# A change to a kernel

A Trainium2 kernel in raw Bass. Each change is traced through the code before it is run; then its result is given, and at the end why.

## The inputs

From the reference program:

~~~python
D_MODEL = 1024
BATCH = 1
SEQ = 512
DEPTH = 2
GRID_W = 64
CTX_LEN = 256
NA_HEADS = 6
NA_DIM = 64
NA_WIN_ROWS = 8
NA_WIN_COLS = 16
MLA_HEADS = 4
MLA_Q_RANK = 256
MLA_KV_RANK = 128
MLA_NOPE = 128
MLA_ROPE = 64
MLA_V = 128
MLA_BLOCK = 128
SWA_HEADS = 6
SWA_KV_HEADS = 2
SWA_DIM = 64
SWA_WINDOW = 128
SWA_BLOCK = 128
N_EXPERTS = 16
EXPERT_FF = 1024
CAPACITY_FACTOR = 2
N_BRANCH = 3
ROPE_BASE = 10000.0
EPS = 1e-6
NA_W = NA_HEADS * NA_DIM
MLA_QK = MLA_NOPE + MLA_ROPE
MLA_W = MLA_HEADS * MLA_V
SWA_W = SWA_HEADS * SWA_DIM
SWA_KV_W = SWA_KV_HEADS * SWA_DIM
IN_SPLITS = (NA_W, NA_W, NA_W, MLA_Q_RANK, MLA_KV_RANK, MLA_ROPE, SWA_W, SWA_KV_W, SWA_KV_W, N_BRANCH * D_MODEL)
D_IN = sum(IN_SPLITS)
kernel_name = 'hybrid_na_mla_swa_ecmoe_dit'
_drawn_inputs = setup_inputs
def setup_inputs(seed: int = 0) -> dict:
    key = jax.random.key(seed)
    ks = jax.random.split(key, 32)
    L, D = DEPTH, D_MODEL
    def nrm(k, shape, scale):
        return jax.random.normal(k, shape, jnp.float32) * scale
    def gain(k, shape):
        return 1.0 + 0.1 * jax.random.normal(k, shape, jnp.float32)
    return {
        'x': nrm(ks[0], (BATCH, SEQ, D), 1.0),
        'c': nrm(ks[1], (BATCH, D), 1.0),
        'ctx': nrm(ks[2], (BATCH, CTX_LEN, D), 1.0),
        'c_ctx': nrm(ks[3], (D,), 1.0),
        'norm1_g': gain(ks[4], (L, D)),
        'norm2_g': gain(ks[5], (L, D)),
        'w_ada': nrm(ks[6], (L, D, 6 * D), 0.5 * D ** -0.5),
        'b_ada': nrm(ks[7], (L, 6 * D), 0.01),
        'w_in': nrm(ks[8], (L, D, D_IN), D ** -0.5),
        'na_q_g': gain(ks[9], (L, NA_DIM)),
        'na_k_g': gain(ks[10], (L, NA_DIM)),
        'na_rpb': nrm(ks[11], (L, NA_HEADS, 2 * NA_WIN_ROWS - 1, 2 * NA_WIN_COLS - 1), 0.5),
        'mla_q_norm': gain(ks[12], (L, MLA_Q_RANK)),
        'mla_w_uq': nrm(ks[13], (L, MLA_Q_RANK, MLA_HEADS * MLA_QK), MLA_Q_RANK ** -0.5),
        'mla_kv_norm': gain(ks[14], (L, MLA_KV_RANK)),
        'mla_w_ukv': nrm(ks[15], (L, MLA_KV_RANK, MLA_HEADS * (MLA_NOPE + MLA_V)), MLA_KV_RANK ** -0.5),
        'mla_q_g': gain(ks[16], (L, MLA_QK)),
        'mla_k_g': gain(ks[17], (L, MLA_QK)),
        'swa_q_g': gain(ks[18], (L, SWA_DIM)),
        'swa_k_g': gain(ks[19], (L, SWA_DIM)),
        'swa_sink': nrm(ks[20], (L, SWA_HEADS), 0.5),
        'w_na_o': nrm(ks[21], (L, NA_W, D), NA_W ** -0.5),
        'w_mla_o': nrm(ks[22], (L, MLA_W, D), MLA_W ** -0.5),
        'w_swa_o': nrm(ks[23], (L, SWA_W, D), SWA_W ** -0.5),
        'w_o': nrm(ks[24], (L, D, D), D ** -0.5),
        'router': nrm(ks[25], (L, D, N_EXPERTS), D ** -0.5),
        'w_gate': nrm(ks[26], (L, N_EXPERTS, D, EXPERT_FF), D ** -0.5),
        'w_up': nrm(ks[27], (L, N_EXPERTS, D, EXPERT_FF), D ** -0.5),
        'w_down': nrm(ks[28], (L, N_EXPERTS, EXPERT_FF, D), EXPERT_FF ** -0.5),
    }
def setup_inputs(seed=0):
    import zlib
    import numpy as np
    out = dict(_drawn_inputs(seed))
    spreads = {}
    factors = {'norm1_g': 6.546,
     'b_ada': 6.248,
     'na_q_g': 8.0,
     'na_k_g': 8.0,
     'na_rpb': 6.832,
     'mla_q_norm': 8.0,
     'mla_kv_norm': 8.0,
     'mla_q_g': 8.0,
     'mla_k_g': 8.0,
     'swa_q_g': 8.0,
     'swa_k_g': 8.0,
     'swa_sink': 8.0}
    for name, (base, spread) in spreads.items():
        noise = np.random.default_rng([zlib.crc32(name.encode()), seed]).standard_normal(out[name].shape)
        drawn = base * np.exp(spread * noise) if base else spread * noise
        out[name] = __import__('jax').numpy.asarray(drawn.astype(out[name].dtype))
    for name, factor in factors.items():
        out[name] = (out[name] * factor).astype(out[name].dtype)
    return out
~~~

## The kernel

This version passes the check below. Parts that the changes do not touch are left out, as marked.

~~~python
from contextlib import ExitStack
import numpy as np
import concourse.bass as bass
from concourse import mybir
F32, F32R = mybir.dt.float32, mybir.dt.float32r
ALU = mybir.AluOpType
ACT = mybir.ActivationFunctionType
AX = mybir.AxisListType
ds = bass.ds
P = 128
GRID_W = 64
NA_HEADS, NA_DIM, NA_WIN_COLS = 6, 64, 16
MLA_HEADS, MLA_Q_RANK, MLA_KV_RANK, MLA_NOPE, MLA_ROPE, MLA_V = 4, 256, 128, 128, 64, 128
MLA_QK = MLA_NOPE + MLA_ROPE
SWA_HEADS, SWA_KV_HEADS, SWA_DIM, SWA_WINDOW = 6, 2, 64, 128
# ... lines 16 to 26 left out
C_SV = C_SK + SWA_KV_HEADS * SWA_DIM
C_GL = C_SV + SWA_KV_HEADS * SWA_DIM
GROUPS = [(C_NAQ, NA_W, False), (C_NAK, NA_W, True), (C_NAV, NA_W, True),
# ... lines 30 to 32 left out
    def __init__(self, eng, sem, base=0):
        self.eng, self.sem, self.base, self.n = eng, sem, base, 0
# ... lines 35 to 38 left out
def constants(S, L):
# ... lines 40 to 52 left out
    c0 = np.clip(col - NA_WIN_COLS // 2, 0, GRID_W - NA_WIN_COLS)
# ... lines 54 to 62 left out
def build(nc, x, c, ctx, c_ctx, norm1_g, norm2_g, w_ada, b_ada, w_in, na_q_g, na_k_g, na_rpb,
          mla_q_norm, mla_w_uq, mla_kv_norm, mla_w_ukv, mla_q_g, mla_k_g, swa_q_g, swa_k_g, swa_sink,
          w_na_o, w_mla_o, w_swa_o, w_o, router, w_gate, w_up, w_down, out, dbg=None, stop=None):
    _, S, D = x.shape
    L = ctx.shape[1]
    DEPTH = w_in.shape[0]
    T = S + L
    NT, NL = T // P, S // P
    KD = D // P
    NM = 6 * KD
    KL, KC = CAPACITY_FACTOR * S // N_EXPERTS, CAPACITY_FACTOR * L // N_EXPERTS
# ... lines 74 to 85 left out
    def sem(stack, name):
        nsem[0] += 1
        stack.sems.append(nc.alloc_semaphore(f"{name}_{nsem[0]}"))
        return stack.sems[-1]
    def sb(stack, name, shape, dtype=F32):
        nsem[0] += 1
        return stack.enter_context(nc.sbuf_tensor(f"{name}_{nsem[0]}", shape, dtype))
# ... lines 93 to 95 left out
    RPBW = 2 * GRID_W - 1
    rpb_pad = nc.dram_tensor("rpb_padded", [DEPTH, GRID_W, NA_HEADS * 15, RPBW], F32, kind="Internal").ap()
    with top:
# ... lines 99 to 107 left out
        ps = top.enter_context(nc.psum_tensor("ps", [P, 8, 512], F32))
        def streams(ctx_too):
            return [(0, 0, S), (1, S, L)][:1 + ctx_too]
        def finish(name):
            return stop == name
        def setup():
            with Scope() as st:
                rows = sb(st, "rows", [P, NT, D])
# ... lines 116 to 120 left out
                def _(sp):
                    sp.dma_start(ident[:], const["ident"]).then_inc(cl, 16)
                    sp.dma_start(crow[0:KD, :], c.rearrange("b (k p) -> (b k) p", p=P)).then_inc(cl, 16)
                    sp.dma_start(crow[KD:2 * KD, :], c_ctx.rearrange("(k p) -> k p", p=P)).then_inc(cl, 16)
                    sp.dma_start(rows[:, 0:NL, :], x[0].rearrange("(t p) d -> p t d", p=P)).then_inc(loaded, 16)
                    sp.dma_start(rows[:, NL:NT, :], ctx[0].rearrange("(t p) d -> p t d", p=P)).then_inc(loaded, 16)
                    sp.dma_start(cos[:].rearrange("p a b -> p (a b)"), const["cos"]).then_inc(cl, 16)
                    sp.dma_start(sin[:].rearrange("p a b -> p (a b)"), const["sin"]).then_inc(cl, 16)
                    sp.wait_ge(cl, 80)
                @block.gpsimd
                def _(pool):
                    nc.gpsimd.memset(ones[:], 1.0).then_inc(ready, 1)
# ... lines 133 to 147 left out
                def _(dve):
                    for k in range(KD):
                        dve.wait_ge(turned, 2 * k + 2)
                        nc.vector.tensor_copy(xT[:, k, 0:S], ps[:, 2 * (k % 2), 0:S]).then_inc(kept_v, 1)
                @block.scalar
                def _(act):
                    act.wait_ge(turned, 1)
                    nc.scalar.activation(cT[:].rearrange("p s k -> p (s k)"), ps[:, 7, 0:2 * KD], ACT.Silu)
                    for k in range(KD):
                        act.wait_ge(turned, 2 * k + 3)
                        nc.scalar.copy(xT[:, k, S:T], ps[:, 2 * (k % 2) + 1, 0:L]).then_inc(kept_a, 1)
        def modulation(l):
            NB = 6 * D // 512
            with Scope() as st:
# ... lines 162 to 164 left out
                wl = [sem(st, f"w_ada_loaded{s}") for s in range(2)]
                vl, mm_done, row_done = sem(st, "vec_loaded"), sem(st, "mod_mm"), sem(st, "mod_row")
# ... lines 167 to 170 left out
                def _(sp):
                    sp.dma_start(vrow[0:NM, :], b_ada[l].rearrange("(k p) -> k p", p=P)).then_inc(vl, 16)
                    sp.dma_start(vrow[NM:NM + KD, :], norm1_g[l].rearrange("(k p) -> k p", p=P)).then_inc(vl, 16)
                    sp.dma_start(vrow[NM + KD:, :], norm2_g[l].rearrange("(k p) -> k p", p=P)).then_inc(vl, 16)
                    for s in range(2):
                        sp.dma_start(wbuf[s][:], wv[:, :, s * 512:(s + 1) * 512]).then_inc(wl[s], 16)
                    with sp.Fori(0, NB // 2 - 1) as i:
                        for s in range(2):
                            sp.wait_ge(mm_done, 2 * i + s + 1)
                            sp.dma_start(wbuf[s][:], wv[:, :, ds((2 * i + s + 2) * 512, 512)]).then_inc(wl[s], 16)
                @block.tensor
                def _(pe):
                    pe.wait_ge(vl, 48)
                    nc.tensor.transpose(ps[:, 4, 0:NM + 2 * KD], vrow[:], ident[0:NM + 2 * KD, 0:NM + 2 * KD]).then_inc(vt, 1)
                    with pe.Fori(0, NB // 2) as i:
                        for s in range(2):
                            pe.wait_ge(wl[s], 16 * i + 16)
# ... lines 188 to 191 left out
                            mm.then_inc(mm_done, 1)
# ... lines 193 to 199 left out
                def _(dve):
# ... lines 201 to 205 left out
                    with dve.Fori(0, NB // 2) as i:
                        for s in range(2):
                            dve.wait_ge(mm_done, 2 * i + s + 1)
# ... lines 209 to 225 left out
        def norm(n, hT, ctx_too, ahead=None):
            W = T if ctx_too else S
            with Scope() as st:
# ... lines 229 to 235 left out
                def _(sp):
                    if ahead:
                        ahead(sp)
                @block.scalar
                def _(act):
                    for k in range(KD):
                        if k >= 2:
                            act.wait_ge(summed, k - 1)
                        nc.scalar.activation(sq[k % 2][:], xT[:, k, 0:W], ACT.Square).then_inc(squared, 1)
# ... lines 245 to 253 left out
                def _(pe):
                    for k in range(KD):
                        pe.wait_ge(squared, k + 1)
                        for s, t0, m in streams(ctx_too):
                            mm = nc.tensor.matmul(ps[:, s, 0:m], ones[:], sq[k % 2][:, t0:t0 + m],
                                                  start=(k == 0), stop=(k == KD - 1))
                        mm.then_inc(summed, 1)
                @block.vector
                def _(dve):
                    dve.wait_ge(summed, KD)
                    for s, t0, m in streams(ctx_too):
                        last = nc.vector.tensor_scalar(rs[:, t0:t0 + m], ps[:, s, 0:m], 1.0 / D, EPS, ALU.mult, ALU.add)
# ... lines 266 to 269 left out
                    for k in range(KD):
                        if k >= 2:
                            dve.wait_ge(done, k - 1)
                        nc.vector.tensor_tensor(tmp[k % 2][:], xT[:, k, 0:W], rs[:], ALU.mult).then_inc(scaled, 1)
        def projection(l, hT, proj, last_layer):
            NK, SLOTS = 2, 2
            with Scope() as st:
                h_hi, h_lo = (sb(st, f"h_{q}", [P, KD, T], F32R) for q in ("hi", "lo"))
                wbuf = [sb(st, f"w_in{s}", [P, NK, 448]) for s in range(SLOTS)]
                w_hi, w_lo = ([sb(st, f"w_in_{q}{s}", [P, NK, 448], F32R) for s in range(SLOTS)] for q in ("hi", "lo"))
                zrow = sb(st, "rpb_rows", [NA_HEADS * 15, DEPTH, RPBW]) if l == 0 else None
                zeroed, padded = sem(st, "rpb_zeroed"), sem(st, "rpb_padded")
                wl = [sem(st, f"w_in_loaded{s}") for s in range(SLOTS)]
                h_hi_made, h_lo_made, w_hi_made, w_lo_made = (sem(st, q) for q in ("h_hi", "h_lo", "w_in_hi", "w_in_lo"))
                multiplied, finished = sem(st, "proj_multiplied"), sem(st, "proj_finished")
                kept = [sem(st, "proj_kept_dve"), sem(st, "proj_kept_act")]
                block = st.enter_context(nc.Block())
                wv = w_in[l].rearrange("(k p) n -> p k n", p=P)
                work = [(g, t) for g in range(len(GROUPS)) for t in range(NT if not last_layer or GROUPS[g][2] else NL)]
                done_by = [sum(w[0] < g for w in work) for g in range(len(GROUPS) + 1)]
                UG = KD // NK
                N = UG * len(GROUPS)
                def unit_done(eng, n):
                    g, u = n // UG, n % UG
                    if u == UG - 1:
                        eng.wait_ge(finished, done_by[g + 1])
                    else:
                        eng.wait_ge(multiplied, g * (UG - 1) + u + 1)
# ... lines 298 to 315 stand in the diff
                    if l == 0:
                        nc.gpsimd.memset(zrow[:], 0.0).then_inc(zeroed, 1)
                @block.tensor
                def _(pe):
                    for n in range(N):
                        g, u = n // UG, n % UG
                        w = GROUPS[g][1]
                        if g == 0:
                            pe.wait_ge(h_hi_made, NK * (u + 1))
                            pe.wait_ge(h_lo_made, NK * (u + 1))
                        pe.wait_ge(w_hi_made, n + 1)
                        pe.wait_ge(w_lo_made, n + 1)
                        for j in range(done_by[g], done_by[g + 1]):
                            t = work[j][1]
                            if u == 0 and j >= 8:
                                pe.wait_ge(kept[j % 2], (j - 8) // 2 + 1)
                            for q in range(NK):
                                k = u * NK + q
                                for h, w_ in ((h_hi, w_hi), (h_hi, w_lo), (h_lo, w_hi)):
                                    mm = nc.tensor.matmul(ps[:, j % 8, 0:w], h[:, k, t * P:(t + 1) * P], w_[n % SLOTS][:, q, 0:w],
                                                          start=(k == 0 and w_ is w_hi and h is h_hi), stop=(k == KD - 1 and h is h_lo))
                            if u == UG - 1:
                                mm.then_inc(finished, 1)
                        if u < UG - 1:
                            mm.then_inc(multiplied, 1)
                def keep(eng, copy, parity, g):
                    for j in range(done_by[g], done_by[g + 1]):
                        if j % 2 == parity:
                            c0, w, _ = GROUPS[g]
                            eng.wait_ge(finished, j + 1)
                            copy(proj[:, work[j][1], c0:c0 + w], ps[:, j % 8, 0:w]).then_inc(kept[parity], 1)
                @block.vector
                def _(dve):
                    for n in range(N):
                        g, w = n // UG, GROUPS[n // UG][1]
                        if g == 0:
                            for k in range(n * NK, (n + 1) * NK):
                                dve.wait_ge(h_hi_made, k + 1)
                                nc.vector.tensor_tensor(h_lo[:, k, :], hT[:, k, :], h_hi[:, k, :].bitcast(F32), ALU.subtract).then_inc(h_lo_made, 1)
                        if n % UG == 1 and g > 0:
                            keep(dve, nc.vector.tensor_copy, 0, g - 1)
                        dve.wait_ge(w_hi_made, n + 1)
                        nc.vector.tensor_tensor(w_lo[n % SLOTS][:, :, 0:w], wbuf[n % SLOTS][:, :, 0:w],
                                                w_hi[n % SLOTS][:, :, 0:w].bitcast(F32), ALU.subtract).then_inc(w_lo_made, 1)
                    keep(dve, nc.vector.tensor_copy, 0, len(GROUPS) - 1)
                @block.scalar
                def _(act):
                    for n in range(N):
                        g, w = n // UG, GROUPS[n // UG][1]
                        if g == 0:
                            for k in range(n * NK, (n + 1) * NK):
                                nc.scalar.copy(h_hi[:, k, :], hT[:, k, :]).then_inc(h_hi_made, 1)
                        if n % UG == 1 and g > 0:
                            keep(act, nc.scalar.copy, 1, g - 1)
                        act.wait_ge(wl[n % SLOTS], 16 * (n // SLOTS + 1))
                        if n >= SLOTS:
                            unit_done(act, n - SLOTS)
                        nc.scalar.copy(w_hi[n % SLOTS][:, :, 0:w], wbuf[n % SLOTS][:, :, 0:w]).then_inc(w_hi_made, 1)
                    keep(act, nc.scalar.copy, 1, len(GROUPS) - 1)
        def statistics(proj, stat, last_layer, ahead):
            full = [(C_NAQ, 64, 12, R_NA), (C_CQ, 256, 1, R_CQ), (C_CKV, 128, 1, R_CKV), (C_KR, 64, 1, R_KR), (C_SQ, 64, 8, R_SW)]
            keys = [(C_NAK, 64, 6, R_NA + 6), (C_CKV, 128, 1, R_CKV), (C_KR, 64, 1, R_KR), (C_SK, 64, 2, R_SW + 6)]
            with Scope() as st:
# ... lines 379 to 383 left out
                def _(sp):
                    ahead(sp)
                @block.scalar
                def _(act):
                    for t in range(NT):
                        if t >= 2:
                            act.wait_ge(summed, t - 1)
                        for c0, w, n, _ in segs[t]:
                            last = nc.scalar.activation(sq[t % 2][:, c0:c0 + n * w], proj[:, t, c0:c0 + n * w], ACT.Square)
                        last.then_inc(squared, 1)
                    act.wait_ge(ch, 4)
                    nc.scalar.activation(stat[:, :, 0:R_KR], stat[:, :, 0:R_KR], ACT.Sqrt).then_inc(root, 1)
                @block.vector
                def _(dve):
# ... lines 398 to 407 left out
                    for r0, r1, w in ((R_NA, R_CQ, 64), (R_CQ, R_CKV, 256), (R_CKV, R_KR, 128)):
                        nc.vector.tensor_scalar(stat[:, :, r0:r1], stat[:, :, r0:r1], 1.0 / w, EPS,
                                                ALU.mult, ALU.add).then_inc(ch, 1)
# ... lines 411 to 577 left out
        def neighbourhood(l, proj, stat, oT, bias, colmask, bl, last_layer):
            nq = NL if last_layer else NT
            keys_of = lambda t: list(range(NT)) if t < NL else list(range(NL, NT))
            with Scope() as st:
# ... lines 582 to 587 left out
                gl, based, gained = (sem(st, q) for q in ("gain_loaded", "bias_ready", "gain_ready"))
                block = st.enter_context(nc.Block())
                U = a.U
                @block.sync
                def _(sp):
                    for n, g in enumerate((na_q_g, na_k_g)):
                        for h in range(2):
                            sp.dma_start(gain[h * 64:(h + 1) * 64, n:n + 1], g[l].rearrange("(d o) -> d o", o=1)).then_inc(gl, 16)
                    sp.wait_ge(gl, 64)
                @block.gpsimd
                def _(pool):
                    pool.wait_ge(bl, 16 + 32 * NA_HEADS)
                    with pool.Fori(0, NA_HEADS // 2) as i:
                        pool.wait_ge(a.maxed, i * U)
                        for h in range(2):
                            last = nc.gpsimd.tensor_tensor(bst[:, h], bias[:, ds(2 * i + h, 1), :].rearrange("p o (j k) -> p (o j) k", k=GRID_W),
                                                           colmask[:].unsqueeze(1).to_broadcast([P, 14, GRID_W]), ALU.add)
                        last.then_inc(based, 1)
# ... lines 606 to 625 left out
                def _(dve):
                    dve.wait_ge(gl, 64)
                    nc.vector.tensor_scalar(gain[:, 0:1], gain[:, 0:1], NA_DIM ** -0.5, None, ALU.mult).then_inc(gained, 1)
                    STEPS = 2 * NL + a.U
# ... lines 630 to 662 left out
        def windowed(l, proj, stat, oT, last_layer):
            nq = NL if last_layer else NT
# ... lines 665 to 667 left out
            with Scope() as st:
# ... lines 669 to 676 left out
                gl = sem(st, "sw_consts_loaded")
                block = st.enter_context(nc.Block())
                U = a.U
                @block.sync
                def _(sp):
                    sp.dma_start(band[:], const["band"]).then_inc(gl, 16)
                    for n, v in enumerate((swa_q_g, swa_k_g)):
                        sp.dma_start(g[n][:], v[l:l + 1, :].to_broadcast([P, 64])).then_inc(gl, 16)
                    sp.dma_start(sink[:], swa_sink[l:l + 1, :].to_broadcast([P, SWA_HEADS])).then_inc(gl, 16)
                    sp.wait_ge(gl, 64)
# ... lines 687 to 712 left out
                def _(dve):
# ... lines 714 to 720 left out
                    STEPS = 2 + 3 * a.U
                    with dve.Fori(0, G) as i:
# ... lines 723 to 730 left out
                        def maximum(hh, t, bank, s):
# ... lines 732 to 736 left out
                            if k:
                                b0 = (k[0] - t + 1) * P
# ... lines 739 to 758 left out
        def latent(l, proj, stat, oT, last_layer):
            nq = NL if last_layer else NT
            keys_of = lambda t: (list(range(NL)) if t < NL else []) + list(range(NL, NT))
            QC = MLA_Q_RANK // P
            with Scope() as st:
# ... lines 764 to 780 left out
                gl, wl, rt, root, upped, unpacked = (sem(st, q) for q in ("mla_consts_loaded", "w_u_loaded", "ranks_turned", "mla_root", "upped", "unpacked"))
# ... lines 782 to 784 left out
                U = a.U
                ctx_kept = lambda q: sum(1 for c in range(q + 1) if c == QC or nq > NL)
                @block.sync
                def _(sp):
# ... lines 789 to 798 left out
                    sp.wait_ge(gl, 16 * (5 + QC))
                @block.tensor
                def _(pe):
# ... lines 802 to 812 left out
                    pe.wait_ge(wl, 32)
                    pe.wait_ge(rk[0], QC + 1)
                    pe.wait_ge(rk[1], ctx_kept(QC))
                    with pe.Fori(0, MLA_HEADS) as i:
# ... lines 817 to 840 left out
                        def scores(hh, t, bank):
                            q0 = slice(t * P, (t + 1) * P)
# ... lines 843 to 848 left out
                def _(dve):
                    pre = Chain(dve, gl, 16 * (5 + QC))
                    dve.wait_ge(gl, 16 * (5 + QC))
# ... lines 852 to 859 left out
                    rope(pre, krope[:], proj[:, :, C_KR:C_SQ].rearrange("p t (o d) -> p t o d", o=1), vst[:, :, 0:64].unsqueeze(2), cg[1], sg[1], NT, 1)\
                        .then_inc(gl, 1)
                    pre.n += 1
                    for q in range(QC + 1):
                        dve.wait_ge(rt, q + 1)
                        b = 2 * (q % 2)
                        if q == QC or nq > NL:
                            nc.vector.tensor_scalar(cT_[:, q, S:T], ps[:, b + 1, 0:L], gain[:, 2 + q:3 + q], None, ALU.mult).then_inc(rk[1], 1)
                    dve.wait_ge(gl, 16 * (5 + QC) + pre.n)
                    dve.wait_ge(rk[1], ctx_kept(QC))
                    STEPS = 7 + a.U
                    with dve.Fori(0, MLA_HEADS) as i:
# ... lines 872 to 885 left out
                        nc.vector.tensor_scalar(r2[:], r2[:], 1.0 / MLA_QK, EPS, ALU.mult, ALU.add).then_inc(root, 1)
# ... lines 887 to 889 left out
                        nc.vector.tensor_tensor(kst[:], kst[:], r2[:, 1].unsqueeze(2).to_broadcast([P, NT, P]), ALU.mult)
                        nc.vector.tensor_tensor(kr, krope[:, :, 0, :], r2[:, 1].unsqueeze(2).to_broadcast([P, NT, 64]), ALU.mult)
                        nc.vector.tensor_tensor(qst, qst, r2[:, 0, 0:nq].unsqueeze(2).to_broadcast([P, nq, MLA_QK]), ALU.mult).then_inc(a.staged, 1)
                        dve.wait_ge(a.staged, 4 * i + 2)
                        rope(chain, qr[:], qst[:, :, P:MLA_QK].unsqueeze(2), part[:, 0:nq], cg[0], sg[0], nq, 1).then_inc(a.staged, 3)
                        for n, (w, x_, bank) in enumerate(((P, kT, 6), (64, krT, 2))):
                            dve.wait_ge(a.q_turned, 4 * i + 2 * n + 2)
                            for c0, m, b in ((0, S, bank), (S, L, bank + 1)):
                                if n == 0:
                                    last = nc.vector.tensor_scalar(x_[:, c0:c0 + m], ps[:, b, 0:m], gain[:, 1:2], None, ALU.mult)
                                else:
                                    last = nc.vector.tensor_copy(x_[:, c0:c0 + m], ps[0:w, b, 0:m])
                            last.then_inc(kept_k, 1)
                        def maximum(hh, t, bank, s):
                            src = ps[:, bank:bank + 2, :].rearrange("p a b -> p (a b)")[:, 0:T] if t < NL else ps[:, bank + 1, 0:L]
                            return nc.vector.tensor_reduce(a.rowmax[:, s, 3:4], src, AX.X, ALU.max, negate=True)
                        a.dve_units(dve, i, chain, maximum)
                        assert chain.n == STEPS, chain.n
                @block.scalar
                def _(act):
                    for q in range(QC + 1):
                        act.wait_ge(rt, q + 1)
                        if q == 0:
                            act.wait_ge(gl, 16 * (5 + QC))
                        nc.scalar.mul(cT_[:, q, 0:S], ps[:, 2 * (q % 2), 0:S], gain[:, 2 + q:3 + q]).then_inc(rk[0], 1)
                    with act.Fori(0, MLA_HEADS) as i:
                        act.wait_ge(upped, 2 * i + 1)
                        for b in range(nq // 2):
                            last = nc.scalar.copy(qst[:, 2 * b:2 * b + 2, :], ps[:, b, 0:2 * MLA_QK].rearrange("p (t w) -> p t w", w=MLA_QK))
                        last.then_inc(unpacked, 1)
                        act.wait_ge(root, 3 * i + 1)
                        nc.scalar.activation(r2[:], r2[:], ACT.Sqrt).then_inc(root, 1)
                        for n, (w, x_, bank) in enumerate(((P, qT, 4), (64, qrT, 0))):
                            act.wait_ge(a.q_turned, 4 * i + 2 * n + 1)
                            for c0, m, b in ((0, S, bank), (S, L, bank + 1))[:1 if nq == NL else 2]:
                                if n == 0:
                                    last = nc.scalar.mul(x_[:, c0:c0 + m], ps[:, b, 0:m], gain[:, 0:1])
                                else:
                                    last = nc.scalar.copy(x_[:, c0:c0 + m], ps[0:w, b, 0:m])
                            last.then_inc(a.qk_kept, 1)
                        a.act_units(act, i, lambda t, bank, s: ps[:, bank:bank + 2, :].rearrange("p a b -> p (a b)")[:, 0:T]
# ... lines 931 to 1002 stand in the diff
                                last = nc.vector.tensor_tensor(m_[:, t0:t0 + m] if b == 0 else prod[:, t0:t0 + m], sig[u % 2][:, t0:t0 + m],
                                                               ps[:, 4 * (u % 2) + 2 + z, 0:m], ALU.mult)
                            if b > 0:
# ... lines 1006 to 1040 stand in the diff
            with Scope() as st:
                wr = sb(st, "router", [P, KD, E])
                aff = sb(st, "affinity", [P, nt, E])
                small = sb(st, "route_small", [P, 2, nt])
                left = sb(st, "left", [E, T])
                top8 = sb(st, "top8", [E, 8])
                zero = sb(st, "zero", [E, S])
                wl, lg, ch, ex, at, hk, ht, kept, pt, zs = (sem(st, q) for q in (
                    "router_loaded", "logits", "route_chain", "aff_exp", "aff_turned", "tokens_kept", "tokens_turned", "aff_kept", "pos_turned", "zeroed"))
                block = st.enter_context(nc.Block())
                @block.sync
                def _(sp):
                    sp.dma_start(wr[:], router[l].rearrange("(k p) e -> p k e", p=P)).then_inc(wl, 16)
                    sp.wait_ge(wl, 16)
                @block.gpsimd
                def _(pool):
                    nc.gpsimd.memset(zero[:], 0.0).then_inc(zs, 1)
                    nc.gpsimd.memset(posm[:], 0.0).then_inc(zs, 1)
                @block.tensor
                def _(pe):
                    pe.wait_ge(wl, 16)
                    for t in range(nt):
# ... lines 1063 to 1087 left out
                def _(act):
                    act.wait_ge(ch, 2)
                    nc.scalar.activation(aff[:], aff[:], ACT.Exp).then_inc(ex, 1)
                    for g in range(2 * nt):
                        act.wait_ge(ht, g + 1)
                        nc.scalar.copy(h2[:, g // 2, (g % 2) * 512:(g % 2 + 1) * 512], ps[:, 2 + g % 4, :]).then_inc(hk, 1)
                @block.vector
                def _(dve):
# ... lines 1096 to 1099 left out
                    nc.vector.tensor_tensor(aff[:], raw, small[:, 0].unsqueeze(2).to_broadcast([P, nt, E]), ALU.subtract).then_inc(ch, 1)
# ... lines 1101 to 1104 left out
                    nc.vector.tensor_tensor(aff[:], aff[:], small[:, 1].unsqueeze(2).to_broadcast([P, nt, E]), ALU.mult).then_inc(ex, 1)
# ... lines 1106 to 1126 left out
        class Ring:
            UNITS, SLOTS = 24, 6
# ... lines 1129 to 1133 left out
            def load(self, sp, l, chunk, q):
                s, j, kh = self.ORDER[q % self.UNITS]
                w = (w_gate, w_up, w_gate, w_up, w_down, w_down)[j]
                half = (0, 0, 1, 1, 0, 1)[j]
                src = w[l].rearrange("e (k p) n -> p (e k) n", p=P)
                sp.dma_start(self.slot[q % self.SLOTS][:], src[:, ds(chunk[2 * s + kh], KD // 2), half * 512:(half + 1) * 512])\
                    .then_inc(self.loaded[q % self.SLOTS], 16)
        def experts(l, ring, h2, posm, posT, affT, ctx_too):
            E = N_EXPERTS
            M = MS if ctx_too else KL
            W = T if ctx_too else S
            zs_ = streams(ctx_too)
            KZ = (KL, KC)
            Q, AHEAD = ring.UNITS, 3
            with Scope() as st:
                slots, slot_of = sb(st, "slots", [P, KL]), sb(st, "slot_of", [P, 2])
                sel = sb(st, "pick_pair", [E, 2 * MS])
                w_hi, w_lo = ([sb(st, f"w_{q}{s}", [P, KD // 2, 512], F32R) for s in range(AHEAD)] for q in ("hi", "lo"))
                oh = [sb(st, f"one_hot{z}", [P, (S, L)[z] // P, 2, KZ[z]]) for z, _, _ in zs_]
                xg_hi, xg_lo = (sb(st, f"gathered_{q}", [P, KD, 2, M], F32R) for q in ("hi", "lo"))
                act_ = [sb(st, f"hidden{s}", [M, FF]) for s in range(2)]
                aT_hi, aT_lo = ([sb(st, f"hidden_T_{q}{s}", [P, FF // P, M], F32R) for s in range(2)] for q in ("hi", "lo"))
# ... lines 1156 to 1159 left out
                xg_hi_made, xg_lo_made, w_hi_made, w_lo_made = (sem(st, "moe_" + q) for q in ("xg_hi", "xg_lo", "w_hi", "w_lo"))
                multiplied, silued, hidden, turned = (sem(st, "moe_" + q) for q in ("multiplied", "silued", "hidden", "turned"))
                aT_hi_made, aT_lo_made, y_act, y_dve = (sem(st, "moe_" + q) for q in ("aT_hi", "aT_lo", "y_act", "y_dve"))
                spread, aff_copied, scatter, scattered, added = (sem(st, "moe_" + q) for q in ("spread", "aff_copied", "scatter", "scattered", "added"))
# ... lines 1164 to 1178 left out
                def _(sp):
                    sp.dma_start(slots[:], const["slots"]).then_inc(consts, 16)
                    sp.dma_start(slot_of[:], const["slot_of"]).then_inc(consts, 16)
                    def load(i, q):
                        sp.wait_ge(w_lo_made, Q * i + q - ring.SLOTS + 1)
                        ring.load(sp, l, [2 * KD * i + c * KD // 2 for c in range(4)], q)
# ... lines 1185 to 1190 left out
                def _(pool):
                    def prepare(i, end):
                        pool.wait_ge(spread, i)
                        for z, _, _ in zs_:
                            k, c0 = KZ[z], 2 * KL * z
                            last = nc.gpsimd.tensor_copy(sel[:, c0:c0 + 2 * k].rearrange("e (a b) -> e a b", b=k),
                                                         ident[0:E, ds(2 * i, 2)].unsqueeze(2).to_broadcast([E, 2, k]))
                        last.then_inc(picked, 1)
                    pairs(pool, prepare)
                @block.tensor
                def _(pe):
# ... lines 1202 to 1246 left out
                    def pair(i, end):
                        for q in range(Q):
# ... lines 1249 to 1251 left out
                            if q == 17:
                                turn(i, 1)
                                pe.wait_ge(picked, i + 1)
                                for z, t0, m in zs_:
                                    w = 2 * KZ[z]
                                    c0 = 2 * KL * z
# ... lines 1258 to 1278 left out
                def _(dve):
                    def split(i, q):
                        dve.wait_ge(w_hi_made, Q * i + q + 1)
                        nc.vector.tensor_tensor(w_lo[q % AHEAD][:], ring.slot[q % ring.SLOTS][:], w_hi[q % AHEAD][:].bitcast(F32),
                                                ALU.subtract).then_inc(w_lo_made, 1)
# ... lines 1284 to 1337 left out
                    def add(i, n):
                        z, t0, m, d = order[n]
                        dve.wait_ge(scattered, i * NS + n + 1)
                        nc.vector.scalar_tensor_tensor(xT[:, d, t0:t0 + m], ps[:, n % 4, 0:m], modT[:, 5 * KD + d, z:z + 1],
                                                       xT[:, d, t0:t0 + m], ALU.mult, ALU.add).then_inc(added, 1)
# ... lines 1343 to 1349 left out
                def _(act):
                    def round_(i, q):
                        act.wait_ge(ring.loaded[q % ring.SLOTS], 16 * (Q // ring.SLOTS * i + q // ring.SLOTS + 1))
                        if q >= AHEAD:
                            act.wait_ge(multiplied, Q * i + q - AHEAD + 1)
                        nc.scalar.copy(w_hi[q % AHEAD][:], ring.slot[q % ring.SLOTS][:]).then_inc(w_hi_made, 1)
# ... lines 1356 to 1387 left out
        def store():
            with Scope() as st:
                rows = sb(st, "out_rows", [P, NL, D])
# ... lines 1391 to 1394 left out
                def _(pe):
                    for j in range(2 * NL):
                        if j >= 4:
                            pe.wait_ge(kept[j % 2], (j - 4) // 2 + 1)
                        for q in range(4):
                            mm = nc.tensor.transpose(ps[:, j % 4, q * P:(q + 1) * P], xT[:, 4 * (j % 2) + q, (j // 2) * P:(j // 2 + 1) * P], ident[:])
                        mm.then_inc(turned, 1)
# ... lines 1402 to 1406 left out
                def _(dve):
                    keep(dve, nc.vector.tensor_copy, 0)
                @block.scalar
                def _(act):
                    keep(act, nc.scalar.copy, 1)
                @block.sync
                def _(sp):
                    for t in range(NL):
                        for parity in range(2):
                            sp.wait_ge(kept[parity], t + 1)
                        sp.dma_start(out[0, t * P:(t + 1) * P, :], rows[:, t, :]).then_inc(stored, 16)
                    sp.wait_ge(stored, 16 * NL)
        setup()
        for l in range(DEPTH):
            last = l == DEPTH - 1
            modulation(l)
            with Scope() as mixed:
                mT = None
                with Scope() as mixers:
                    hT = sb(mixers, "hT", [P, KD, T])
                    oT = sb(mixers, "oT", [P, 10, T])
# ... lines 1428 to 1440 left out
                    mT = sb(mixers, "mT", [P, KD, T])
# ... lines 1442 to 1472 left out
~~~

## The check

Each version is built for the chip and then run in the instruction-level simulator with its race detector on. The run must end, and the outputs must be finite and agree with the reference within bounds. A version can fail by a data race, a semaphore race, a deadlock, NaN or inf, wrong values, a read of memory that it has not written, or a refusal by the build. The simulator fills memory that was never written with NaN and refuses most reads of bytes that still belong to an earlier tile.

## Change 1, to the kernel above

~~~diff
--- before.py
+++ after.py
@@ -298,18 +298,20 @@
                 @block.sync
                 def _(sp):
                     for n in range(N):
+                        if n == 4 and l == 0:
+                            sp.wait_ge(zeroed, 1)
+                            for m in range(DEPTH):
+                                sp.dma_start(zrow[:, m, 48:79], na_rpb[m].rearrange("h r c -> (h r) c")).then_inc(padded, 16)
+                        if n == 8 and l == 0:
+                            sp.wait_ge(padded, 16 * DEPTH)
+                            for m in range(DEPTH):
+                                sp.dma_start(rpb_pad[m].rearrange("q r c -> r q c"), zrow[:, m].unsqueeze(1).to_broadcast([NA_HEADS * 15, GRID_W, RPBW])).then_inc(padded, 16)
                         g, u = n // UG, n % UG
                         c0, w, _ = GROUPS[g]
                         if n >= SLOTS:
                             sp.wait_ge(w_lo_made, n - SLOTS + 1)
                         sp.dma_start(wbuf[n % SLOTS][:, :, 0:w], wv[:, u * NK:(u + 1) * NK, c0:c0 + w]).then_inc(wl[n % SLOTS], 16)
                     if l == 0:
-                        sp.wait_ge(zeroed, 1)
-                        for n in range(DEPTH):
-                            sp.dma_start(zrow[:, n, 48:79], na_rpb[n].rearrange("h r c -> (h r) c")).then_inc(padded, 16)
-                        sp.wait_ge(padded, 16 * DEPTH)
-                        for n in range(DEPTH):
-                            sp.dma_start(rpb_pad[n].rearrange("q r c -> r q c"), zrow[:, n].unsqueeze(1).to_broadcast([NA_HEADS * 15, GRID_W, RPBW])).then_inc(padded, 16)
                         sp.wait_ge(padded, 32 * DEPTH)
                 @block.gpsimd
                 def _(pool):
@@ -931,72 +933,102 @@
                                     if t < NL else ps[:, bank + 1, 0:L], oT)
         def merge(l, hT, oT, mT, ctx_too):
             W = T if ctx_too else S
-            CW = 256
             rows = ((w_na_o, 0, 3), (w_mla_o, 6, 4), (w_swa_o, 3, 3))
+            RAW, SPLIT = 3, 2
             with Scope() as st:
-                wg = [sb(st, f"w_gate_logits{s}", [P, 3, KD, CW]) for s in range(2)]
-                wy = [sb(st, f"w_branch{s}", [P, 10, CW]) for s in range(2)]
+                h_hi, h_lo = (sb(st, f"hm_{q}", [P, KD, W], F32R) for q in ("hi", "lo"))
+                wg = [sb(st, f"w_gates{s}", [P, KD, P]) for s in range(RAW)]
+                w_hi, w_lo = ([sb(st, f"w_gates_{q}{s}", [P, KD, P], F32R) for s in range(SPLIT)] for q in ("hi", "lo"))
+                wy = [sb(st, f"w_branch{s}", [P, 10, P]) for s in range(2)]
                 sig = [sb(st, f"gate{s}", [P, W]) for s in range(2)]
                 prod = sb(st, "gated", [P, W])
-                wl = [sem(st, f"w_merge_loaded{s}") for s in range(2)]
+                gl = [sem(st, f"w_gates_loaded{s}") for s in range(RAW)]
+                yl = [sem(st, f"w_branch_loaded{s}") for s in range(2)]
+                h_hi_made, h_lo_made, w_hi_made, w_lo_made = (sem(st, "merge_" + q) for q in ("h_hi", "h_lo", "w_hi", "w_lo"))
                 logits, ys, sigs, gated, ch = (sem(st, q) for q in ("logits", "branch_out", "gates", "gated", "merge_chain"))
                 block = st.enter_context(nc.Block())
-                LOADS = 7
-                UN = 2 * 2 * 3
-                units = [(s, dc, b) for s in range(2) for dc in range(2) for b in range(3)]
+                UN = 2 * 3
+                NI = KD // 2
+                units = [(dc, b) for dc in range(2) for b in range(3)]
                 @block.sync
                 def _(sp):
-                    def load(s, c0):
-                        for b in range(3):
-                            sp.dma_start(wg[s][:, b], w_in[l].rearrange("(k p) n -> p k n", p=P)[:, :, ds(C_GL + b * D + c0, CW)]).then_inc(wl[s], 16)
-                        for w, q0, nq in rows[:2]:
-                            sp.dma_start(wy[s][:, q0:q0 + nq], w[l].rearrange("(k p) n -> p k n", p=P)[:, :, ds(c0, CW)]).then_inc(wl[s], 16)
-                        for g in range(2):
-                            sp.dma_start(wy[s][g * 64:(g + 1) * 64, 3:6],
-                                         w_swa_o[l].rearrange("(g j d) n -> g d j n", g=2, d=64)[g][:, :, ds(c0, CW)]).then_inc(wl[s], 16)
-                    for s in range(2):
-                        load(s, s * CW)
-                    with sp.Fori(0, D // CW // 2 - 1) as i:
-                        for s in range(2):
-                            sp.wait_ge(ys, i * UN + 6 * (s + 1))
-                            load(s, (2 * i + 2 + s) * CW)
+                    def load(i, u):
+                        dc, b = units[u]
+                        n = i * UN + u
+                        c0 = i * 2 * P + dc * P
+                        if b == 0:
+                            if not isinstance(i, int):
+                                sp.wait_ge(ys, n - 3)
+                            for w, q0, nq in rows[:2]:
+                                sp.dma_start(wy[dc][:, q0:q0 + nq], w[l].rearrange("(k p) n -> p k n", p=P)[:, :, ds(c0, P)]).then_inc(yl[dc], 16)
+                            for g in range(2):
+                                sp.dma_start(wy[dc][g * 64:(g + 1) * 64, 3:6],
+                                             w_swa_o[l].rearrange("(g j d) n -> g d j n", g=2, d=64)[g][:, :, ds(c0, P)]).then_inc(yl[dc], 16)
+                        if not isinstance(i, int) or u >= RAW:
+                            sp.wait_ge(w_lo_made, n - RAW + 1)
+                        sp.dma_start(wg[u % RAW][:], w_in[l].rearrange("(k p) n -> p k n", p=P)[:, :, ds(C_GL + b * D + c0, P)]).then_inc(gl[u % RAW], 16)
+                    for u in range(UN):
+                        load(0, u)
+                    with sp.Fori(1, NI) as i:
+                        for u in range(UN):
+                            load(i, u)
                 @block.tensor
                 def _(pe):
-                    with pe.Fori(0, D // CW // 2) as i:
-                        for u, (s, dc, b) in enumerate(units):
-                            if u % 6 == 0:
-                                pe.wait_ge(wl[s], 16 * LOADS * i + 16 * LOADS)
-                            pe.wait_ge(gated, i * UN + u - 1 if u >= 1 else i * UN)
+                    with pe.Fori(0, NI) as i:
+                        for u, (dc, b) in enumerate(units):
+                            n = i * UN + u
+                            pe.wait_ge(gated, n - 1 if u >= 1 else n)
+                            pe.wait_ge(w_hi_made, n + 1)
+                            pe.wait_ge(w_lo_made, n + 1)
                             b0 = 4 * (u % 2)
+                            for k in range(KD):
+                                if u == 0:
+                                    pe.wait_ge(h_hi_made, k + 1)
+                                    pe.wait_ge(h_lo_made, k + 1)
+                                for w, h in ((w_hi, h_hi), (w_hi, h_lo), (w_lo, h_hi)):
+                                    for z, t0, m in streams(ctx_too):
+                                        mm = nc.tensor.matmul(ps[:, b0 + z, 0:m], w[u % SPLIT][:, k, :], h[:, k, t0:t0 + m],
+                                                              start=(k == 0 and w is w_hi and h is h_hi), stop=(k == KD - 1 and w is w_lo))
+                            mm.then_inc(logits, 1)
+                            if b == 0:
+                                pe.wait_ge(yl[dc], 64 * i + 64)
+                            _, q0, nq = rows[b]
                             for z, t0, m in streams(ctx_too):
-                                for k in range(KD):
-                                    mm = nc.tensor.matmul(ps[:, b0 + z, 0:m], wg[s][:, b, k, dc * P:(dc + 1) * P], hT[:, k, t0:t0 + m],
-                                                          start=(k == 0), stop=(k == KD - 1))
-                            mm.then_inc(logits, 1)
-                            _, q0, n = rows[b]
-                            for z, t0, m in streams(ctx_too):
-                                for q in range(n):
-                                    mm = nc.tensor.matmul(ps[:, b0 + 2 + z, 0:m], wy[s][:, q0 + q, dc * P:(dc + 1) * P], oT[:, q0 + q, t0:t0 + m],
-                                                          start=(q == 0), stop=(q == n - 1))
+                                for q in range(nq):
+                                    mm = nc.tensor.matmul(ps[:, b0 + 2 + z, 0:m], wy[dc][:, q0 + q, :], oT[:, q0 + q, t0:t0 + m],
+                                                          start=(q == 0), stop=(q == nq - 1))
                             mm.then_inc(ys, 1)
                 @block.scalar
                 def _(act):
-                    with act.Fori(0, D // CW // 2) as i:
+                    for k in range(KD):
+                        nc.scalar.copy(h_hi[:, k, :], hT[:, k, 0:W]).then_inc(h_hi_made, 1)
+                    with act.Fori(0, NI) as i:
                         for u in range(UN):
-                            act.wait_ge(logits, i * UN + u + 1)
-                            act.wait_ge(gated, i * UN + u - 1 if u >= 1 else i * UN)
+                            n = i * UN + u
+                            act.wait_ge(gl[u % RAW], 16 * (UN // RAW * i + u // RAW + 1))
+                            act.wait_ge(logits, n - 1 if u >= 1 else n)
+                            nc.scalar.copy(w_hi[u % SPLIT][:], wg[u % RAW][:]).then_inc(w_hi_made, 1)
+                            act.wait_ge(logits, n + 1)
+                            act.wait_ge(gated, n - 1 if u >= 1 else n)
                             for z, t0, m in streams(ctx_too):
                                 last = nc.scalar.activation(sig[u % 2][:, t0:t0 + m], ps[:, 4 * (u % 2) + z, 0:m], ACT.Sigmoid)
                             last.then_inc(sigs, 1)
                 @block.vector
                 def _(dve):
-                    STEPS = 8
-                    with dve.Fori(0, D // CW // 2) as i:
+                    for k in range(KD):
+                        dve.wait_ge(h_hi_made, k + 1)
+                        nc.vector.tensor_tensor(h_lo[:, k, :], hT[:, k, 0:W], h_hi[:, k, :].bitcast(F32), ALU.subtract).then_inc(h_lo_made, 1)
+                    STEPS = 4
+                    with dve.Fori(0, NI) as i:
                         chain = Chain(dve, ch, i * STEPS)
-                        for u, (s, dc, b) in enumerate(units):
+                        def split(u):
+                            dve.wait_ge(w_hi_made, i * UN + u + 1)
+                            nc.vector.tensor_tensor(w_lo[u % SPLIT][:], wg[u % RAW][:], w_hi[u % SPLIT][:].bitcast(F32), ALU.subtract).then_inc(w_lo_made, 1)
+                        def gate(u):
+                            dc, b = units[u]
                             dve.wait_ge(sigs, i * UN + u + 1)
                             dve.wait_ge(ys, i * UN + u + 1)
-                            m_ = mT[:, ds((2 * i + s) * 2 + dc, 1), :].rearrange("p o t -> p (o t)")
+                            m_ = mT[:, ds(2 * i + dc, 1), :].rearrange("p o t -> p (o t)")
                             if b > 0:
                                 dve.wait_ge(gated, i * UN + u)
                             for z, t0, m in streams(ctx_too):
@@ -1006,35 +1038,77 @@
                                 chain.link(last)
                                 last = nc.vector.tensor_tensor(m_[:, 0:W], m_[:, 0:W], prod[:], ALU.add)
                             last.then_inc(gated, 1)
+                        for u in range(UN):
+                            split(u)
+                            if u >= 1:
+                                gate(u - 1)
+                        gate(UN - 1)
                         assert chain.n == STEPS
         def output_projection(l, mT, ctx_too):
+            W = T if ctx_too else S
+            RAW, SPLIT = 3, 2
             with Scope() as st:
-                w = sb(st, "w_o", [P, KD, D])
-                wl, mm_done, added = sem(st, "w_o_loaded"), sem(st, "w_o_mm"), sem(st, "w_o_added")
+                m_hi, m_lo = (sb(st, f"m_{q}", [P, KD, W], F32R) for q in ("hi", "lo"))
+                w = [sb(st, f"w_o{s}", [P, KD, P]) for s in range(RAW)]
+                w_hi, w_lo = ([sb(st, f"w_o_{q}{s}", [P, KD, P], F32R) for s in range(SPLIT)] for q in ("hi", "lo"))
+                wl = [sem(st, f"w_o_loaded{s}") for s in range(RAW)]
+                m_hi_made, m_lo_made, w_hi_made, w_lo_made = (sem(st, "w_o_" + q) for q in ("m_hi", "m_lo", "w_hi", "w_lo"))
+                multiplied, added = sem(st, "w_o_multiplied"), sem(st, "w_o_added")
                 block = st.enter_context(nc.Block())
                 @block.sync
                 def _(sp):
-                    sp.dma_start(w[:], w_o[l].rearrange("(k p) n -> p k n", p=P)).then_inc(wl, 16)
-                    sp.wait_ge(wl, 16)
+                    for d in range(KD):
+                        if d >= RAW:
+                            sp.wait_ge(w_lo_made, d - RAW + 1)
+                        sp.dma_start(w[d % RAW][:], w_o[l].rearrange("(k p) n -> p k n", p=P)[:, :, d * P:(d + 1) * P]).then_inc(wl[d % RAW], 16)
                 @block.tensor
                 def _(pe):
-                    pe.wait_ge(wl, 16)
                     for d in range(KD):
                         if d >= 2:
                             pe.wait_ge(added, d - 1)
-                        for z, t0, m in streams(ctx_too):
-                            for k in range(KD):
-                                mm = nc.tensor.matmul(ps[:, 2 * (d % 2) + z, 0:m], w[:, k, d * P:(d + 1) * P], mT[:, k, t0:t0 + m],
-                                                      start=(k == 0), stop=(k == KD - 1))
-                        mm.then_inc(mm_done, 1)
+                        pe.wait_ge(w_hi_made, d + 1)
+                        pe.wait_ge(w_lo_made, d + 1)
+                        for k in range(KD):
+                            if d == 0:
+                                pe.wait_ge(m_hi_made, k + 1)
+                                pe.wait_ge(m_lo_made, k + 1)
+                            for w_, x in ((w_hi, m_hi), (w_hi, m_lo), (w_lo, m_hi)):
+                                for z, t0, m in streams(ctx_too):
+                                    mm = nc.tensor.matmul(ps[:, 2 * (d % 2) + z, 0:m], w_[d % SPLIT][:, k, :], x[:, k, t0:t0 + m],
+                                                          start=(k == 0 and w_ is w_hi and x is m_hi), stop=(k == KD - 1 and w_ is w_lo))
+                        mm.then_inc(multiplied, 1)
+                @block.scalar
+                def _(act):
+                    for n in range(KD + SPLIT):
+                        if n < KD:
+                            nc.scalar.copy(m_hi[:, n, :], mT[:, n, 0:W]).then_inc(m_hi_made, 1)
+                        if n >= SPLIT:
+                            d = n - SPLIT
+                            act.wait_ge(wl[d % RAW], 16 * (d // RAW + 1))
+                            if d >= SPLIT:
+                                act.wait_ge(multiplied, d - SPLIT + 1)
+                            nc.scalar.copy(w_hi[d % SPLIT][:], w[d % RAW][:]).then_inc(w_hi_made, 1)
                 @block.vector
                 def _(dve):
-                    for d in range(KD):
-                        dve.wait_ge(mm_done, d + 1)
+                    def add(d):
+                        dve.wait_ge(multiplied, d + 1)
                         for z, t0, m in streams(ctx_too):
                             last = nc.vector.scalar_tensor_tensor(xT[:, d, t0:t0 + m], ps[:, 2 * (d % 2) + z, 0:m],
                                                                   modT[:, 2 * KD + d, z:z + 1], xT[:, d, t0:t0 + m], ALU.mult, ALU.add)
                         last.then_inc(added, 1)
+                    def split(d):
+                        dve.wait_ge(w_hi_made, d + 1)
+                        nc.vector.tensor_tensor(w_lo[d % SPLIT][:], w[d % RAW][:], w_hi[d % SPLIT][:].bitcast(F32), ALU.subtract).then_inc(w_lo_made, 1)
+                    for k in range(KD):
+                        dve.wait_ge(m_hi_made, k + 1)
+                        nc.vector.tensor_tensor(m_lo[:, k, :], mT[:, k, 0:W], m_hi[:, k, :].bitcast(F32), ALU.subtract).then_inc(m_lo_made, 1)
+                        if k in (3, 4):
+                            split(k - 3)
+                    for d in range(SPLIT, KD):
+                        split(d)
+                        add(d - SPLIT)
+                    for d in range(KD - SPLIT, KD):
+                        add(d)
         def route(l, h2T, h2, posm, posT, affT, ctx_too):
             nt = NT if ctx_too else NL
             E = N_EXPERTS
~~~

### Trace

1. The diff, in order.
- `projection`, sync: the `zrow` loads and `rpb_pad` stores move to n == 4 and n == 8. Semaphores are `zeroed` and `padded`.
- `merge` buffers: `h_hi`/`h_lo`, three raw `wg` slots, two `w_hi`/`w_lo` slots, two narrower `wy` slots, with semaphores `gl`, `yl`, `h_*_made`, `w_*_made`.
- `merge` sync: loads are per unit, with i = 0 unrolled and `Fori(1, NI)` after it.
- `merge` tensor: three F32R products for the logits in banks b0+z, and the fp32 branch product in b0+2+z.
- `merge` scalar and vector: the split, the `Fori` bounds, `STEPS` 8 to 4, and `split(u)` before `gate(u - 1)`.
- `output_projection`: `m_hi`/`m_lo`, three raw `w_o` slots, two split slots, a new scalar block and a reordered vector block.

2. Projection. `zeroed` comes from the GpSimd memset, and `sp.wait_ge(zeroed, 1)` precedes the two `zrow` loads. They raise `padded` to 32. At n = 8, `sp.wait_ge(padded, 16 * DEPTH)` waits for the full 32 before any store adds to it, so no store can meet that wait. The final wait is 64. The inner variable is now `m`, so `n` survives. KD = 8 and NK = 2 give UG = 4, and many groups exist, so both indices are reached. This closes.

3. Merge, raw slots. Unit n loads into u % 3 after `w_lo_made >= n - 2`, which means unit n-3 was split. That split waited for `w_hi_made`, so both readers of the slot are finished. For i = 0, units 0 to 2 go straight in and unit 3 waits for 1. In a middle trip, i = 2 and u = 1, n = 13 and the wait is 11. In the last, n = 23, it is 21. The scalar wait on `gl` is 16·(2i + u//3 + 1): 16 for unit 0, 32 for unit 3, 48 for unit 6, matching two loads per slot per trip.

4. Merge, branch slots. Each `wy[dc]` load is four DMAs, 64 per trip, against `64 * i + 64`. Is the old content still being read? For u = 0, i = 1 the wait is `ys >= 3`, after units 0 to 2; for u = 3 it is `ys >= 6`, after units 3 to 5. Rows 0:3, 6:10 and both halves of 3:6 are written. Closed by `sp.wait_ge(ys, n - 3)`.

5. Merge, split slots. `w_hi[u % 2]` is rewritten in unit n after `logits >= n - 1`, so unit n-2's matmuls are complete. The Trainium skill's TensorE page says matmuls complete in program order, so the increment on the last one covers the rest. `w_lo` is written after `w_hi_made >= n + 1` and inherits that order.

6. Merge, does it deadlock? Scalar makes w_hi 0 and waits for logits 1. Vector does `split(0)`, tensor runs unit 0, and scalar does sigmoid 0 then w_hi 1. Vector does `split(1)`, then `gate(0)`. Tensor unit 2 needs `gated >= 1`, which exists. At i = 1, u = 0 tensor and scalar need `gated >= 6`; `gate(5)` closes the vector trip before the next split, so it is supplied. All eight `h_hi` copies precede the scalar loop, so unit 0's k waits also end.

7. Merge, PSUM and values. `start` is true once per bank, at k = 0 with `w_hi`, `h_hi`, and the two streams use different banks. Banks are reused after `gated >= n - 1`, and that gate waited for both `sigs` and `ys`. `sig` reuse has the same wait. Four of six units have b > 0, which agrees with `STEPS = 4`. `mT` indices run from 0 to 7 and the columns match.

8. Space. Merge at W = 768 needs 48 + 12 + 16 + 10 + 6 + 3 = 95 KiB, against 77 before. With `hT` 24, `oT` 30, `mT` 24 and `xT` 24, that is 197 KiB. Projection holds `xT`, `hT`, `oT`, 48 KiB of h splits, about 52.5 KiB of `proj` and 21 KiB of weights, about 200 KiB, plus the same persistent tensors. Whether anything from the left-out lines near 1428 stays allocated is not printed. Output projection needs 48 + 12 + 16 = 76 KiB, less than merge. Operands of F32R matmuls are F32R on both sides, as written by scalar and vector.

9. Output projection, scalar queue by hand, KD = 8, SPLIT = 2.
- n = 0, 1: m_hi 0 and 1.
- n = 2: m_hi 2, then d = 0: `wl[0] >= 16`, w_hi 0.
- n = 3: m_hi 3, then w_hi 1.
- n = 4: m_hi 4, so `m_hi_made` is 5. Then d = 2 with `wl[2] >= 16`, which the third unconditioned load supplies, and `act.wait_ge(multiplied, d - SPLIT + 1)`, that is `multiplied >= 1`.

Who raises `multiplied` to 1? Only `mm.then_inc(multiplied, 1)` at the end of tensor's d = 0.

10. Tensor at d = 0: `w_hi_made >= 1` and `w_lo_made >= 1` are met, because vector reaches `split(0)` after k = 3. Inside, `pe.wait_ge(m_hi_made, k + 1)` passes for k = 0 to 4. At k = 5 it needs 6. The sixth increment is m_hi 5, issued by scalar at n = 5, behind the wait of n = 4. The scalar queue is in order, so that copy cannot pass the wait. Can another engine supply it? `m_hi_made` has no other producer. Vector finishes `m_lo` up to k = 4, does `split(1)`, then also waits for `m_hi_made >= 6`.

11. The cycle is scalar waiting for `multiplied >= 1`, tensor waiting for `m_hi_made >= 6`, and scalar owing that copy later in its own queue. It holds in layer 0 on every schedule and whatever the DMA timing. Sync also stops at d = 5, needing `w_lo_made >= 3`, but it is only a bystander.

12. Weighing. The projection and merge changes trace clean in the printed lines. The space total depends partly on unseen lines but stays below the projection's peak. The output projection has a circular wait with no alternative increment, so the forecast is a hang at layer 0's output projection, after merge completes.

Verdict before the run: it deadlocks (chance of passing: 2 in 100).

### Result

The version deadlocked.

~~~text
DeadlockException: Deadlock detected!
simulate(): machine quiescent with 19 timeline(s) still parked — deadlock:
  core 0 I-4895: parked on SemWait { wait: SyncWait { sync_type: semaphore, id: 106, ant_name: Some("w_o_w_lo_241"), wait_mode: sem_ge_imm, wait_value: Some(3), wait_reg: None }, receive_overhead_ns: 0 }
  core 0 I-4945: parked on SemWait { wait: SyncWait { sync_type: semaphore, id: 103, ant_name: Some("w_o_m_hi_238"), wait_mode: sem_ge_imm, wait_value: Some(6), wait_reg: None }, receive_overhead_ns: 12 }
  core 0 I-5337: parked on SemWait { wait: SyncWait { sync_type: semaphore, id: 107, ant_name: Some("w_o_multiplied_242"), wait_mode: sem_ge_imm, wait_value: Some(1), wait_reg: None }, receive_overhead_ns: 8 }
  core 0 I-5373: parked on SemWait { wait: SyncWait { sync_type: semaphore, id: 103, ant_name: Some("w_o_m_hi_238"), wait_mode: sem_ge_imm, wait_value: Some(6), wait_reg: None }, receive_overhead_ns: 7 }
[cut]
~~~

## Trying a fix

Steps 9 to 11 found it. The message, cut after four lines, shows `w_o_multiplied_242` parked at 1 (I-5337) and `w_o_m_hi_238` at 6 (I-4945, I-5373); `w_o_w_lo_241` at 3 is sync at d = 5. A repair must issue every `m_hi` copy before the first `multiplied` wait.

~~~diff
--- before.py
+++ after.py
@@ -1080,9 +1080,9 @@
                 @block.scalar
                 def _(act):
-                    for n in range(KD + SPLIT):
+                    for n in range(2 * KD - SPLIT):
                         if n < KD:
                             nc.scalar.copy(m_hi[:, n, :], mT[:, n, 0:W]).then_inc(m_hi_made, 1)
-                        if n >= SPLIT:
-                            d = n - SPLIT
+                        if SPLIT <= n < 2 * SPLIT or n >= KD:
+                            d = n - SPLIT if n < KD else n - KD + SPLIT
                             act.wait_ge(wl[d % RAW], 16 * (d // RAW + 1))
                             if d >= SPLIT:
~~~

Scalar makes `w_hi` 0 and 1 at n = 2 and 3, finishes the eight `m_hi` copies, then makes `w_hi` 2 to 7 at n = 8 to 13. Tensor's d = 0 can then end and raise `multiplied`. Each slot's waits and the space are unchanged, and `split(0)` and `split(1)` still find their inputs. The remaining risk is a fault that the hang hid in layer 0's later stages or in layer 1; the counts here close. Chance of passing: 92 in 100.

The patched version passed the check.

The run confirms the cure: all eight `m_hi` copies now precede the first `multiplied` wait, `w_hi` 0 and 1 keep their places, and no wait is added or dropped. Nothing is given up, since the later rounds could not have run earlier. "A repair must" is too strong: copies on another queue would also serve. The version was not run on a chip, and no run tested the merge and projection hunks alone.

## Why change 1 failed

The rule comes from the code: an increment issued behind a wait on the same queue cannot help to meet that wait. Before the change these lines had no such queue: tensor read `mT` directly and waited for a single load of `w_o`.

A chip would hang too (not run): the waits are the kernel's own, and the Trainium skill's page on debugging hangs lists unsatisfiable semaphore waits as a cause.

The trace in hindsight. The forecast was right. Step 9 decided it by running the scalar queue to n = 4, and steps 10 and 11 closed the cycle; these three hold. Step 8 and the space remark in step 12 rest on left-out lines, since the allocations of `proj` and the persistent tensors are not all printed. The failing version built and ran, which settles that doubt about space. The patched version keeps the merge and projection changes, and in its run the simulator reported no fault in them.

To carry over. For each wait on an in-order queue, check that nothing it needs, directly or through other queues, is issued behind it on that queue; here the wait for the first matmul group stood ahead of copies that the group's k loop still needed.
